# A change to a kernel

A Trainium2 kernel in raw Bass. Each change is traced through the code before it is run; then its result is given, and at the end why.

## The inputs

From the reference program:

~~~python
D_MODEL = 2048
BATCH = 1
SEQ = 256
DEPTH = 1
N_BRANCHES = 3
POOL_WINDOWS = (2, 4, 8, 16)
N_POOL_GROUPS = 4
POOL_DIM = D_MODEL // 2
POOL_GROUP_DIM = POOL_DIM // N_POOL_GROUPS
CONV_DIM = D_MODEL // 2
CONV_WIDTH = 3
N_HEADS = 8
HEAD_DIM = 128
N_KV_HEADS = 2
GROUP = N_HEADS // N_KV_HEADS
ATTN_DIM = N_HEADS * HEAD_DIM
IDX_HEADS = 16
IDX_DIM = 64
TOPK_MAX = 256
Q_BLOCK = 128
NUM_BUCKETS = 32
MAX_EXACT = NUM_BUCKETS // 2
MAX_DISTANCE = 128
BRANCH_DIM = D_MODEL // 2
MLP_HIDDEN = 4 * D_MODEL
NORM_EPS = 1e-6
IN_SPLITS = (POOL_DIM, CONV_DIM, CONV_DIM, CONV_DIM, ATTN_DIM, N_KV_HEADS * HEAD_DIM,
             N_KV_HEADS * HEAD_DIM, IDX_HEADS * IDX_DIM, IDX_DIM, IDX_HEADS)
IN_WIDTH = sum(IN_SPLITS)
CTX_LEN = 256
GRID_W = 64
ATT_W = (3 * D_MODEL) // 4
N_Q_HEADS = ATT_W // HEAD_DIM
N_KV_HEADS_2 = 4
Q_PER_KV = N_Q_HEADS // N_KV_HEADS_2
KV_W = N_KV_HEADS_2 * HEAD_DIM
FNET_W = D_MODEL // 4
N_FNET_GROUPS = 4
FNET_GROUP = FNET_W // N_FNET_GROUPS
def setup_inputs(seed=0):
    out = dict(first_inputs(seed))
    for name, value in second_inputs(seed + 1).items():
        if name != "x":
            out[name + "_2"] = value
    return out
def setup_inputs(seed=0):
    import zlib
    import numpy as np
    out = dict(_drawn_inputs(seed))
    spreads = {}
    factors = {'ctx_2': 5.758,
     'b_ada_2': 8.0,
     'norm_g_2': 8.0,
     'q_norm_g_2': 8.0,
     'k_norm_g_2': 8.0,
     'final_g_2': 5.563}
    for name, (base, spread) in spreads.items():
        noise = np.random.default_rng([zlib.crc32(name.encode()), seed]).standard_normal(out[name].shape)
        drawn = base * np.exp(spread * noise) if base else spread * noise
        out[name] = __import__('jax').numpy.asarray(drawn.astype(out[name].dtype))
    for name, factor in factors.items():
        out[name] = (out[name] * factor).astype(out[name].dtype)
    return out
~~~

## The kernel

This version passes the check below. Parts that the changes do not touch are left out, as marked.

~~~python
import math
from collections import defaultdict
from contextlib import ExitStack
import numpy as np
import concourse.bass as bass
from concourse import mybir
from concourse.alu_op_type import AluOpType as ALU
ACT = mybir.ActivationFunctionType
AX = mybir.AxisListType.X
F32 = mybir.dt.float32
F32R = mybir.dt.float32r
D = 2048
# ... lines 13 to 45 left out
RELEASES = {"copy": 2, "kk": 2, "vw": 2, "pool": 2, "cu": 2, "cc": 2, "cb": 2, "gate": 4, "br": 2, "wo": 2, "up": 2, "dn": 2,
            "qk": 2, "v": 2, "silu": 2, "gate2": 4, "pb": 2, "pa": 2, "o2": 2}
class Job:
    def __init__(self, name, mode, x, w, cols, ep, arg=None, nkt=16, kt0=0, wk0=0, fresh=False):
        self.name, self.mode, self.x, self.cols, self.ep, self.arg = name, mode, x, cols, ep, arg
# ... lines 51 to 59 left out
def job_list(a):
    w_in, w_in2 = a["w_in"][0], a["w_in_2"][0]
    wbr, wg = a["w_branch"][0], a["w_gate"][0]
    def blk(c0):
        return [(c0, 512)]
    jobs = [Job("qi0", "W", "x0", w_in, blk(5632), "copy", fresh=True),
            Job("qi1", "W", "x0", w_in, blk(6144), "copy"),
            Job("kk", "W", "x0", w_in, [(5120, 256), (6656, 64), (6656, 64)], "kk"),
            Job("vw", "T", "x0", w_in, [(5376, 256), (6720, 16)], "vw"),
# ... lines 69 to 99 left out
    def pa(c):
        return [Job(f"pa{c}", "W", "att", a["w_proj_a_2"][0], blk(512 * c), "pa", c, nkt=12, fresh=c == 0)]
    jobs += g2(0) + g2(1) + pa(0) + pa(1) + g2(2) + pa(2) + g2(3) + pa(3)
    jobs += [Job(f"o2{c}", "T", "mg", a["w_out_2"][0], blk(512 * c), "o2", c, fresh=c == 0) for c in range(4)]
    return jobs
def program(nc, a, out, scratch_e, scratch_x):
    ctx = ExitStack()
    with ctx:
        ctx.enter_context(nc.allow_low_precision("float32 values are kept in two exact float32r parts"))
        jobs = job_list(a)
        chunks, of, given = [], {}, [0, 0]
        for i, j in enumerate(jobs):
            of[j.name] = j
            j.pair, j.first = i % 2, len(chunks)
            chunks += [(j, k) for k in range(0, j.nkt, KC)]
            j.end = len(chunks)
            j.before = given[j.pair]
            given[j.pair] += RELEASES[j.ep]
            j.after = given[j.pair]
        NQ = len(chunks)
        ends = {j.end - 1: j for j in jobs}
        ada_after = defaultdict(list)
        n = 0
        for q in (list(range(of["qi1"].first + 2, of["vw"].first, 3)) + list(range(of["pool0"].first, NQ, 3)))[:13] + list(range(of["q0"].first + 2, NQ, 3))[:51]:
            ada_after[q].append(n)
            n += 1
        for q in list(range(of["ga1"].first + 3, NQ, 3))[:31] + [of["ga1"].first + 99]:
            ada_after[q].append(n)
            n += 1
        loads = []
        ada_at = {}
        for q in range(NQ):
            loads.append(("w", q))
            for i in ada_after[q]:
                ada_at[i] = q
                loads.append(("ada", i))
        pe_at, act_at, dve_at = defaultdict(list), defaultdict(list), defaultdict(list)
        def side(table, q, part, *arg):
            table[q].append((part, arg))
        side(pe_at, 5, "vectors_b")
        side(dve_at, 6, "vectors_b", 0)
        side(act_at, 6, "vectors_b")
        side(dve_at, 7, "vectors_b", 1)
        for u in range(2, 8):
            side(pe_at, u - 1, "turn_x", u)
# ... lines 145 to 152 stand in the diff
            side(pe_at, q, "index_dots", u)
            side(act_at, q + 1, "index_relu", u)
            side(dve_at, q + 1 + 2 * (u % 2), "index_sum", u)
        for tt in range(2):
            for r in range(4):
                side(dve_at, of["vw"].end + 25 + 4 * tt + r, "top_rounds", tt, r)
        for g in range(4):
            q = of["vw"].end + 11 + 4 * g
            side(dve_at, q, "pool_window", g)
            side(pe_at, q + 2, "pool_weight", g)
            side(act_at, q + 3, "pool_scale", g)
            side(dve_at, q + 3, "pool_low", g)
        for b in range(2):
            for c in range(4):
                side(dve_at, of[f"cc{b}"].end + 1 + c, "conv_taps", b, c)
        for i in range(4):
            q = of["q1"].end + 2 + 10 * i
            for h in (2 * i, 2 * i + 1):
                side(pe_at, q, "scores1", h)
                side(dve_at, q + 1, "softmax1_max", h)
                side(act_at, q + 1, "softmax1_exp", h)
                side(dve_at, q + 2, "softmax1_scale", h)
                side(pe_at, q + 5, "turn1", h)
                side(act_at, q + 6, "turn1", h)
                side(pe_at, q + 8, "values1", h)
                side(act_at, q + 9, "values1", h)
                side(dve_at, q + 9, "values1", h)
        side(dve_at, 20, "fold_map")
        for j in range(8):
            for f in range(2):
                side(dve_at, ada_at[8 * j + 7] - 2 + f, "ada_quarters", j, f)
        side(pe_at, ada_at[63] + 2, "ada_fold")
        side(dve_at, ada_at[63] + 3, "ada_columns")
        for tt in range(2):
            side(dve_at, of["wo3"].end + tt, "x1_add", tt)
        for tt in range(2):
            q = of["wo0"].first + 3 + 2 * tt
            side(act_at, q, "ctx_square", tt)
            side(dve_at, q, "row_var", 1, tt)
            side(dve_at, q + 1, "row_norm", 1, tt)
            q = of["wo3"].end + 1 + tt
            side(act_at, q, "x1_square", tt)
            side(dve_at, q, "row_var", 2, tt)
            side(dve_at, q + 1, "row_norm", 2, tt)
            q = of["dn33"].end + 1 + tt
            side(dve_at, q, "mlp_add", tt)
            q = of["dn33"].end + 2 + tt
            side(act_at, q, "x2_square", tt)
            side(dve_at, q, "row_var", 3, tt)
            side(dve_at, q + 1, "row_norm", 3, tt)
        for s, q0, n in ((1, of["wo0"].first + 9, 1), (2, of["kc"].first + 6, 2), (3, of["vc"].first + 7, 2)):
            for i in range(8):
                side(pe_at, q0 + i // 4 * (4 // n), "turn_x", 8 * s + i)
                side(act_at, q0 + i // n, "turn_x", 8 * s + i)
                side(dve_at, q0 + i // n, "turn_x", 8 * s + i)
        for s, name in enumerate(("kc", "k", "qq0", "qq1", "qq2")):
            q = of[name].end
            for tt in range(2):
# ... lines 211 to 218 stand in the diff
            for h in (2 * i, 2 * i + 1):
                side(pe_at, q, "scores2", h)
                side(dve_at, q + 1, "softmax2_max", h)
                side(act_at, q + 1, "softmax2_exp", h)
                side(dve_at, q + 1, "softmax2_scale", h)
                side(pe_at, q + 3, "turn2", h)
                side(act_at, q + 4, "turn2", h)
                side(pe_at, q + 6, "values2", h)
                side(dve_at, q + 7, "values2", h)
                side(act_at, q + 7, "values2", h)
        for g in range(4):
            q = of["zb"].end + 2 + 3 * g
            side(pe_at, q, "fourier_t", g)
            side(act_at, q + 1, "fourier_t", g)
            if g:
                side(act_at, q + 1, "fourier_d", g - 1)
            side(pe_at, q + 3, "fourier_d", g)
            dve_at[q + 4].insert(0, ("fourier_d", (g,)))
            if g == 3:
                side(act_at, q + 4, "fourier_d", g)
        top = [(nc.sbuf_base + 63) // 64 * 64]
        def at(name, shape, off, dt=F32):
            return nc.alloc_sbuf_tensor_at(name, shape, dt, offset=off)
        def sb(name, shape, dt=F32):
            size = 4 * int(np.prod(shape[1:]))
            t = at(name, shape, top[0], dt)
            top[0] += (size + 31) // 32 * 32
            return t
        raw = [sb(f"raw{i}", [128, KC, 512]) for i in range(NRAW)]
        def line(shift):
            top[0] += (shift - top[0]) % 256
            return top[0]
        def split_buffers(name, stand):
            w = {"T": [], "W": []}
            for i in range(NSPL):
                o = line(64)
                for mode, shift in (("T", 0), ("W", stand)):
                    w[mode].append(at(f"{name}{mode}{i}", [128, KC, 512], o + shift, F32R))
                top[0] = o + stand + 4 * KC * 512
            return w
        whi, wlo = split_buffers("whi", 64), split_buffers("wlo", 192)
        op0_at = line(64)
        op0h, op0l = sb("op0h", [128, 16, 256], F32R), sb("op0l", [128, 16, 256], F32R)
        op1_at = line(64)
        op1h, op1l = sb("op1h", [128, 16, 256], F32R), sb("op1l", [128, 16, 256], F32R)
        tmp = [sb(f"tmp{i}", [128, 512]) for i in range(6)]
        ident = sb("ident", [128, 128])
        vat = sb("vat", [128, 112])
        vbt = sb("vbt", [128, 114])
        csil = sb("csil", [128, 32])
        abt = sb("abt", [128, 32, 2])
        acol = sb("acol", [128, 16, 2])
        quad = sb("quad", [128, 4])
        a5 = tmp[5]
        gqk = sb("gqk", [128, 2, 128])
        mhalf = sb("mhalf", [128, 4])
        recip = sb("recip", [128, 16])
        stat = sb("stat", [128, 420])
        ss_all = sb("ss_all", [128, 3, 2, 4])
        big = line(64)
        assert big + 72 * 1024 <= nc.sbuf_usable_end, (big, nc.sbuf_usable_end)
        def bg(name, shape, kb, dt=F32):
            return at(name, shape, big + int(kb * 1024), dt)
        qb = bg("qb", [128, 8, 256], 0)
        kt1 = bg("kt1", [128, 2, 256], 8)
        kid = bg("kid", [128, 256], 10)
        v1 = bg("v1", [128, 2, 256], 11)
        wi = bg("wi", [128, 2, 16], 13)
        bt = bg("bt", [128, 8, 256], 14)
        pu = [bg("pu0", [128, 4, 264], 14), bg("pu1", [128, 4, 264], 48)]
        wsum = [bg("wsum0", [128, 2, 264], 18.25), bg("wsum1", [128, 2, 264], 28)]
        sc = bg("sc", [128, 2, 256], 22)
        wk = bg("wk", [128, 2, 256], 24)
        mk = bg("mk", [128, 2, 256], 26)
        mx = bg("mx", [128, 16, 256], 28)
        cu = bg("cu", [128, 4, 256], 32)
        pw = bg("pw", [128, 4, 2, 256], 36)
        junk0 = bg("junk0", [128, 2048], 36)
        cz = bg("cz", [128, 4, 258], 44)
        gt = [bg(f"gt{i}", [128, 4, 256], 44 + 4 * i) for i in range(2)]
# ... lines 299 to 305 stand in the diff
        vsu = bg("vsu", [128, 128], 44)
        erow = bg("erow", [128, 384], 22)
        ktc = bg("ktc", [128, 4, 256], 0)
        vc = bg("vc", [128, 2, 512], 4)
        X = bg("X", [128, 2, 2048], 8)
        macc = bg("macc", [128, 2, 2048], 24)
        hch, hcl = bg("hch", [128, 16, 256], 40, F32R), bg("hcl", [128, 16, 256], 56, F32R)
        g1b = bg("g1b", [128, 2048], 0)
        ctxs = at("ctxs", [128, 2, 2048], op0_at)
        ctxj = at("ctxj", [128, 2048], op0_at + 16384)
        zs = bg("zs", [128, 16, 256], 8)
        qt = bg("qt", [128, 12, 256], 24)
        ktx = bg("ktx", [128, 4, 256], 36)
        vx = bg("vx", [128, 2, 512], 40)
        rct = bg("rct", [128, 2, 512], 44)
        rst = bg("rst", [128, 2, 512], 48)
        ub = bg("ub", [128, 2, 512], 52)
        cst = bg("cst", [128, 2, 256], 56)
        cdt = bg("cdt", [128, 2, 128], 60)
        rot = [bg(f"rot{i}", [128, 512], 61 + 2 * i) for i in range(4)]
        mgh, mgl = bg("mgh", [128, 16, 256], 24, F32R), bg("mgl", [128, 16, 256], 40, F32R)
        ga = [bg(f"ga{i}", [128, 4, 256], 56 + 4 * i) for i in range(2)]
        gb = [bg(f"gb{i}", [128, 4, 256], 64 + 4 * i) for i in range(2)]
        gbc = bg("gbc", [128, 2048], 0)
        X2 = bg("X2", [128, 2, 2048], 8)
        fgb = at("fgb", [128, 2048], op1_at)
        hi_of = {"x0": op0h, "x1": op0h, "x2": op0h, "pool": op1h, "conv": op1h, "mix": op1h, "hid0": op1h, "hid1": op1h, "hid2": op1h,
                 "hid3": op1h, "att": op1h, "four": op1h, "ya": yah, "ctx": hch, "mg": mgh}
        lo_of = {"x0": op0l, "x1": op0l, "x2": op0l, "pool": op1l, "conv": op1l, "mix": op1l, "hid0": op1l, "hid1": op1l, "hid2": op1l,
                 "hid3": op1l, "att": op1l, "four": op1l, "ya": yal, "ctx": hcl, "mg": mgl}
        columns = {}
        used = [0]
        def col(name, n=2):
            if name not in columns:
                columns[name] = used[0]
                used[0] += n
                assert used[0] <= 420
            return stat[:, columns[name]:columns[name] + n]
        bank = [ctx.enter_context(nc.psum_tensor(f"ps{i}", [128, 512], F32)) for i in range(8)]
        def pair_of(job):
            return bank[2 * job.pair], bank[2 * job.pair + 1]
        def half(ps):
            return ps[:, :].rearrange("p (k t) -> p k t", k=2)
        def sem(name):
# ... lines 350 to 361 left out
        s_cm, s_gqk, s_oneh, s_relb, s_pm, s_pw = sem("cm"), sem("gqk"), sem("oneh"), sem("rel_bias"), sem("recip"), sem("pw")
# ... lines 363 to 365 left out
        s_turn, s_turned, s_oper = sem("x_turned"), sem("x_scaled"), sem("x_operand")
        s_skew, s_erow, s_erow_v, s_erow_w, s_bt = sem("bias_copies"), sem("bias_row"), sem("bias_row_read"), sem("bias_row_stored"), sem("bias_table")
# ... lines 368 to 390 left out
        s_fgb, s_o2v, s_o2sq, s_o2g, s_fin, s_fina = (
            sem("final_gain"), sem("x3_rows"), sem("x3_square"), sem("x3_gained"), sem("out_rows0"), sem("out_rows1"))
        s_out = [sem(f"out{i}") for i in range(5)]
        norms = [("x0", 0), ("x0", 1), ("ctx", 0), ("ctx", 1), ("mixed", 0), ("mixed", 1), ("x1", 0), ("x1", 1), ("kc", 0), ("kc", 1),
                 ("mlp", 0), ("mlp", 1), ("x2", 0), ("x2", 1), ("k", 0), ("k", 1), ("qq0", 0), ("qq0", 1), ("qq1", 0), ("qq1", 1),
                 ("qq2", 0), ("qq2", 1), ("x3", 0), ("x3", 1)]
        norm_no = {v: i + 1 for i, v in enumerate(norms)}
        QK = ("kc", "k", "qq0", "qq1", "qq2")
        SILU = ("za0", "za1", "zb", "za2")
        ROWS = ("x0", "ctx", "x1", "x2")
        def norm_col(name, tt):
            w = 4 if name in QK else 1
            c = col(f"n_{name}{tt}", 2 * w)
            return c[:, 0:w], c[:, w:2 * w]
        block = ctx.enter_context(nc.Block())
        @block.sync
        def _(sp):
            def rows_of(x, tt):
                return a[x][0, 128 * tt:128 * tt + 128, :]
            for t in range(2):
                sp.dma_start(x0[:, t, :], rows_of("x", t)).then_inc(s_x[t], 16)
            sp.dma_start(ident[:, :], a["k_ident"]).then_inc(s_ident, 16)
            sp.dma_start(vst[0:64, :], a["norm_gains"].rearrange("l g (r c) -> (l g r) c", c=128)).then_inc(s_va, 16)
            sp.dma_start(vst[64:112, :], a["b_gate"].rearrange("l g (r c) -> (l g r) c", c=128)).then_inc(s_va, 16)
            for i, (kind, m) in enumerate(loads):
                if i == 4:
                    r0 = 0
                    for name, n, pat in (("pool_scale", 8, "l (r c) -> (l r) c"), ("conv_w", 24, "l k (r c) -> (l k r) c"),
                                         ("norm_g_2", 16, "l (r c) -> (l r) c"), ("q_norm_g_2", 1, None), ("k_norm_g_2", 1, None),
                                         ("c_2", 16, "l (r c) -> (l r) c"), ("c_ctx_2", 16, "(r c) -> r c")):
                        sp.dma_start(vsu[r0:r0 + n, :], a[name] if pat is None else a[name].rearrange(pat, c=128)).then_inc(s_vb, 16)
                        r0 += n
                    sp.dma_start(vsu[82:114, :], a["b_ada_2"][:, 0:4096].rearrange("l (r c) -> (l r) c", c=128)).then_inc(s_vb, 16)
                if i >= NRAW:
                    was, mm = loads[i - NRAW]
                    if was == "w":
                        sp.wait_ge(s_lo, mm + 1)
                    else:
                        sp.wait_ge(s_ada, mm + 1)
                if kind == "w":
                    job, k = chunks[m]
                    o = 0
                    for c0, cn in job.cols:
                        sp.dma_start(raw[i % NRAW][:, 0:KC, o:o + cn], job.w[:, k:k + KC, c0:c0 + cn]).then_inc(s_raw[i % NRAW], 16)
                        o += cn
                else:
                    j, k = m // 8, m % 8 * KC
# ... lines 438 to 448 stand in the diff
        landed, fills = {}, [0] * NRAW
        for i, (kind, m) in enumerate(loads):
            fills[i % NRAW] += 16 * (len(chunks[m][0].cols) if kind == "w" else 1)
            landed[kind, m] = (i % NRAW, fills[i % NRAW])
        @block.gpsimd
        def _(pool):
            def rstd(name, tt):
                r = norm_no[name, tt]
                dst = norm_col(name, tt)[1]
                pool.wait_ge(s_var, r)
                pool.tensor_tensor(dst, dst, mhalf[:, 0:dst.shape[-1]], ALU.pow).then_inc(s_rstd, 1)
            def ada_sum(j):
                g = gbc[:, 512 * (j - 8):512 * (j - 7)]
                pool.wait_ge(s_ada, 8 * j + 8)
                pool.partition_all_reduce(tmp[4 + j % 2][:, :], tmp[4 + j % 2][:, :], 128, bass.bass_isa.ReduceOp.add).then_inc(s_adam[j % 2], 1)
                pool.wait_ge(s_a5, 32)
                pool.wait_ge(s_adam[j % 2], 1 + (j - 8) // 2)
                pool.tensor_tensor(g, g, tmp[4 + j % 2][:, :], ALU.add).then_inc(s_adav, 1)
            pool.memset(mhalf[:, :], -0.5).then_inc(s_const, 1)
            pool.wait_ge(s_const, 1)
            rstd("x0", 0)
            rstd("x0", 1)
            pool.wait_ge(s_raw[0], 16)
            pool.dma_start(oneh[0:32, :], a["k_onehot"]).then_inc(s_oneh, 16)
            pool.dma_start(cm[:, :, :], a["k_cm"].rearrange("p (t s) -> p t s", t=2)).then_inc(s_cm, 16)
            pool.dma_start(gqk[:, 0, :], a["q_norm_g_2"].partition_broadcast(128).rearrange("p a n -> p (a n)")).then_inc(s_gqk, 16)
            pool.dma_start(gqk[:, 1, :], a["k_norm_g_2"].partition_broadcast(128).rearrange("p a n -> p (a n)")).then_inc(s_gqk, 16)
            pool.dma_start(recip[:, :], a["k_recip"]).then_inc(s_pm, 16)
            pool.dma_start(a5[0:32, 0:8], a["rel_bias"]).then_inc(s_relb, 16)
            pool.dma_start(pw[:, :, :, :], a["pool_w"].rearrange("l g (c p) d -> p (l g) c d", p=128)).then_inc(s_pw, 16)
            pool.wait_ge(s_erow_v, 1)
            pool.dma_start(bass.AP(scratch_e.tensor, 8 * SKEW, [[384, 8], [1, 384]]), erow[0:8, :]).then_inc(s_erow_w, 16)
            pool.wait_ge(s_pe, of["pool1"].first)
            pool.wait_ge(s_erow_w, 16)
            pool.dma_start(bass.AP(scratch_e.tensor, 0, [[SKEW, 8], [513, 128], [1, 384]]),
                           bass.AP(scratch_e.tensor, 8 * SKEW, [[384, 8], [0, 128], [1, 384]])).then_inc(s_skew, 16)
            pool.wait_ge(s_skew, 16)
            pool.wait_ge(s_pwm, 4)
            pool.dma_start(bt[:, :, :], bass.AP(scratch_e.tensor, 127, [[512, 128], [SKEW, 8], [1, 256]])).then_inc(s_bt, 16)
            pool.wait_ge(s_ya, 8)
            pool.dma_start(g1b[:, :], a["norm_gains"][0, 1:2, :].partition_broadcast(128).rearrange("p a n -> p (a n)")).then_inc(s_g1b, 16)
            for i in range(4):
                t, c = i // 2, 1024 * (i % 2)
                pool.wait_ge(s_pe, of["g20"].first + 8 + 6 * i)
                pool.dma_start(X[:, t, c:c + 1024], a["x"][0, 128 * t:128 * t + 128, c:c + 1024]).then_inc(s_xr, 16)
            for i in range(4):
                t, c = i // 2, 1024 * (i % 2)
                pool.wait_ge(s_pe, of["g23"].end + 2 * i)
# ... lines 497 to 506 left out
            for c in range(4):
                if c >= 2:
                    pool.wait_ge(s_gained, c - 1)
                else:
                    pool.wait_ge(s_pe, of["dn23"].end)
# ... lines 512 to 519 left out
            pool.wait_ge(s_pe, of["vc"].end)
# ... lines 521 to 542 left out
            pool.wait_ge(s_pe, of["pa3"].end)
            pool.dma_start(fgb[:, :], a["final_g_2"].partition_broadcast(128)).then_inc(s_fgb, 16)
            ada_sum(11)
            rstd("x3", 0)
            rstd("x3", 1)
        @block.tensor
        def _(pe):
            def turn_x0(u):
                if u == 1:
                    pe.wait_ge(s_vat, 1)
                if u in (2, 3):
                    pe.wait_ge(s_x0a, 1)
                else:
                    pe.wait_ge(s_x0n, (3, 4, 0, 0, 6, 6, 6, 6)[u])
                if u >= 2:
                    pe.wait_ge(s_oper, u - 1)
                for kt in (2 * u, 2 * u + 1):
                    for tt in range(2):
                        mm = pe.transpose(bank[4 + kt % 4][:, 128 * tt:128 * tt + 128], x0[:, tt, 128 * kt:128 * kt + 128], ident[:, :])
                    mm.then_inc(s_turn0, 1)
            def turn_x(u):
                s, kp = u // 8, u % 8
                if s == 0:
                    turn_x0(u)
                    return
                src = (None, ctxs, macc, macc)[s]
                ps = bank[4 + u % 4]
                if kp == 0:
                    pe.wait_ge(s_rows, 2 * s)
                if kp >= 4:
                    pe.wait_ge(s_turned, u - 11)
                elif kp == 0 and s == 1:
                    pe.wait_ge(s_ya, 8)
                    pe.wait_ge(s_acol, 1)
                elif s == 2:
                    pe.wait_ge(s_turned, u - 11)
                elif kp == 0 and s == 3:
                    pe.wait_ge(s_qkr, 2)
                for i in range(4):
                    kt, tt = 2 * kp + i // 2, i % 2
                    mm = pe.transpose(ps[:, 128 * i:128 * i + 128], src[:, tt, 128 * kt:128 * kt + 128], ident[:, :])
                mm.then_inc(s_turn, 1)
            def vectors_b():
                pe.wait_ge(s_vb, 128)
                pe.transpose(bank[3][:, 128:242], vsu[0:114, :], ident[0:114, 0:114]).then_inc(s_vsu, 1)
# ... lines 588 to 595 stand in the diff
            def index_dots(u):
                tt, par, i = units[u]
                nh, nk = (2, 256) if tt else (4, 128)
                lo, ps = 64 * par, bank[4 + u % 2]
                if u == 0:
                    pe.wait_ge(s_pair[of["qi0"].pair], of["qi0"].after)
                    pe.wait_ge(s_pair[of["qi1"].pair], of["qi1"].after)
                    pe.wait_ge(s_pair[of["kk"].pair], of["kk"].after)
                    pe.wait_ge(s_erow_v, 1)
                if u >= 2:
                    pe.wait_ge(s_idxr, u - 1)
                for j in range(nh):
                    h = par + 2 * (nh * i + j)
                    mm = pe.matmul(ps[:, j * nk:(j + 1) * nk], qb[lo:lo + 64, h // 2, 128 * tt:128 * tt + 128], kid[lo:lo + 64, 0:nk],
                                   start=True, stop=True)
                mm.then_inc(s_idx, 1)
            def pool_weight(g):
                if g == 0:
                    pe.wait_ge(s_pw, 16)
                pe.wait_ge(s_winr, g + 1)
                if g:
                    pe.wait_ge(s_psc, 2 * g)
                for dt in range(2):
                    for ct in range(2):
                        mm = pe.matmul(bank[7][:, 256 * dt:256 * dt + 256], pw[:, g, ct, 128 * dt:128 * dt + 128],
                                       tmp[4][:, 256 * ct:256 * ct + 256], start=ct == 0, stop=ct == 1)
                mm.then_inc(s_pwm, 1)
            def scores1(h):
                ps = bank[4 + h % 2]
                if h == 0:
                    pe.wait_ge(s_pair[of["q0"].pair], of["q0"].after)
                    pe.wait_ge(s_pair[of["q1"].pair], of["q1"].after)
                    pe.wait_ge(s_idxr, 12)
                if h >= 2:
                    pe.wait_ge(s_ya, h - 1)
                pe.matmul(ps[:, 0:128], qb[:, h, 0:128], kt1[:, h // 4, 0:128], start=True, stop=True)
                pe.matmul(ps[:, 128:384], qb[:, h, 128:256], kt1[:, h // 4, 0:256], start=True, stop=True).then_inc(s_sc1, 1)
            def turn1(h):
                ps, p = bank[4 + h % 2], tmp[2 + 2 * (h % 2)]
                pe.wait_ge(s_p1, h + 1)
                for i in range(3):
                    mm = pe.transpose(ps[:, 128 * i:128 * i + 128], p[:, 128 * i:128 * i + 128], ident[:, :])
                mm.then_inc(s_tr1, 1)
            def values1(h):
# ... lines 640 to 645 left out
            def turn_qk(s, tt):
# ... lines 647 to 718 left out
            parts = {"turn_x": turn_x, "vectors_b": vectors_b, "bias_row": bias_row, "ada_fold": ada_fold, "index_dots": index_dots, "pool_weight": pool_weight,
                     "scores1": scores1, "turn1": turn1, "values1": values1, "turn_x": turn_x,
                     "turn_qk": turn_qk, "scores2": scores2, "turn2": turn2, "values2": values2, "fourier_t": fourier_t, "fourier_d": fourier_d}
            def operand_wait(job, k):
                if job.x in ("x0", "ctx", "x1", "x2"):
                    pe.wait_ge(s_oper, 8 * ("x0", "ctx", "x1", "x2").index(job.x) + k // 2 + 1)
# ... lines 725 to 740 left out
            def chunk(q, tts=(0, 1), half=None):
# ... lines 742 to 753 left out
                for kk in range(KC):
                    if q == 0:
                        pe.wait_ge((s_lo0, s_lo)[kk], 1)
                        pe.wait_ge((s_oper0, s_oper)[kk], 1)
                    ka, first, last = job.kt0 + k + kk, k + kk == 0, k + kk == job.nkt - 1
                    if job.mode == "T":
# ... lines 760 to 763 left out
                        for o, tt, c0, c1 in parts_of:
                            rows = slice(tt, 256, 2) if job.name == "ub" else slice(128 * tt, 128 * tt + 128)
                            th, tl = xh[:, ka, rows], xl[:, ka, rows]
                            pe.matmul(o, th, h[:, kk, c0:c1], start=first, stop=False, skip_group_check=True)
                            pe.matmul(o, th, l[:, kk, c0:c1], start=False, stop=False, skip_group_check=True)
                            mm = pe.matmul(o, tl, h[:, kk, c0:c1], start=False, stop=last, skip_group_check=True)
# ... lines 770 to 796 left out
            assert not any(pe_at[q] for q in range(NQ - NSPL, NQ))
            for q in range(NQ - NSPL):
                for name, arg in pe_at[q]:
# ... lines 800 to 807 left out
        def _(act):
# ... lines 809 to 832 left out
            def turn_x(u):
# ... lines 834 to 839 left out
                if kp >= 2:
                    act.wait_ge(s_oper, u - 1)
# ... lines 842 to 890 left out
            def turn_qk(s, tt):
# ... lines 892 to 923 left out
            parts = {"vectors_b": vectors_b, "ctx_square": ctx_square, "x1_square": x1_square, "x2_square": x2_square, "turn_x": turn_x, "index_relu": index_relu,
                     "pool_scale": pool_scale, "softmax1_exp": softmax1_exp,
                     "turn1": turn1, "values1": values1, "scale_qk": scale_qk, "turn_qk": turn_qk, "softmax2_exp": softmax2_exp, "turn2": turn2,
# ... lines 927 to 966 left out
            def ep_br(job, b0, b1):
# ... lines 968 to 970 left out
                if c == 0:
                    act.wait_ge(s_pe, of["b13"].end)
# ... lines 973 to 981 left out
            def ep_up(job, b0, b1):
                blk, c = job.arg
                for i, b in ((0, b0), (1, b1)):
# ... lines 985 to 989 left out
                    elif u == 0:
                        act.wait_ge(s_oper, 24)
                    act.activation(tmp[2 + u % 4][:, :], b[:, :], ACT.Relu).then_inc(s_pair[job.pair], 1)
                for i in range(2):
                    u, k = 8 * blk + 2 * c + i, 4 * c + 2 * i
                    if u == 0:
                        act.wait_ge(s_pe, of["wo3"].end)
                    elif c == 0 and i == 0:
                        act.wait_ge(s_pe, of[f"dn{blk - 1}3"].end)
# ... lines 999 to 1028 left out
                dst = {"vc": vc, "vx": vx, "ub": ub}[job.arg]
                for tt, b in ((0, b0), (1, b1)):
                    act.activation(dst[:, tt, :], b[:, :], ACT.Copy).then_inc(s_pair[job.pair], 1)
            def ep_silu(job, b0, b1):
                if job.arg == 0:
                    act.wait_ge(s_xw, 16)
                for i, b in ((0, b0), (1, b1)):
                    k = job.arg + 2 * i
                    act.activation(zs[:, k:k + 2, :], half(b), ACT.Sigmoid).then_inc(s_sig, 1)
            def ep_gate2(job, b0, b1):
                which, c = job.arg
                buf = (ga if which == "a" else gb)[c % 2]
                if c >= 2:
                    act.wait_ge(s_mg, 2 * c - 2)
                else:
                    act.wait_ge(s_four, 4)
                    act.wait_ge(s_rot, 10)
                    act.wait_ge(s_qkt, 10)
                for m in range(4):
                    b = (b0, b1)[m // 2]
                    act.activation(buf[:, m, :], b[:, 256 * (m % 2):256 * (m % 2) + 256], ACT.Sigmoid).then_inc(s_pair[job.pair], 1)
            def ep_pa(job, b0, b1):
                c = job.arg
                for i in range(2):
                    k = 4 * c + 2 * i
                    if k == 0:
                        act.wait_ge(s_av2, 12)
                        act.wait_ge(s_ft, 4)
                    act.wait_ge(s_mgv, 2 * c + i + 1)
                    act.activation(mgh[:, k:k + 2, :], ga[c % 2][:, 2 * i:2 * i + 2, :], ACT.Copy).then_inc(s_mghi, 1)
            def ep_o2(job, b0, b1):
                c = job.arg
                for tt in range(2):
                    if c == 3 and tt == 1:
                        for i in range(2):
                            act.wait_ge(s_o2v, 8 + i)
                            act.activation(tmp[3][:, 256 * i:256 * i + 256], X2[:, 1, 1536 + 256 * i:1792 + 256 * i], ACT.Square,
                                           accum_out=col("x3_halves")[:, i:i + 1]).then_inc(s_o2sq, 1)
                        break
                    act.wait_ge(s_o2v, 2 * c + tt + 1)
                    act.activation(tmp[2 * (c % 2) + tt][:, :], X2[:, tt, 512 * c:512 * c + 512], ACT.Square,
                                   accum_out=ss_all[:, 2, tt, c:c + 1]).then_inc(s_o2sq, 1)
                if c == 3:
                    act.wait_ge(s_rstd, norm_no["x3", 1])
# ... lines 1073 to 1078 stand in the diff
                act.wait_ge(s_x[t], 16)
                if t:
                    act.wait_ge(s_sumsq, 1)
                act.activation(junk0[:, 0:1024], x0[:, t, 0:1024], ACT.Square, accum_out=col("x0_parts")[:, t:t + 1]).then_inc(s_sumsq, 1)
            for i in range(3):
                high(i)
                if i == 0:
                    act.wait_ge(s_vat, 1)
                turn_x(i)
                if i == 1:
                    act.wait_ge(s_rstd, 2)
                    x = x0[:, 1, 512:1024]
                    act.activation(x, x, ACT.Copy, scale=norm_col("x0", 1)[1]).then_inc(s_x0a, 1)
            for q in range(NQ):
                for name, arg in act_at[q]:
                    parts[name](*arg)
                if q + AHEAD < NQ:
                    high(q + AHEAD)
                if q in ends and ends[q].ep in eps:
                    if q < NQ - 1:
                        act.wait_ge(s_pe, q + 1)
                    eps[ends[q].ep](ends[q], *pair_of(ends[q]))
        @block.vector
        def _(v):
            own = Steps(s_dve)
            def low_first(kk):
                v.wait_ge(s_hi, 1)
                v.tensor_tensor(wlo["W"][0][:, kk, :], raw[0][:, kk, :], whi["W"][0][:, kk, :].bitcast(F32), ALU.subtract).then_inc((s_lo0, s_lo)[kk], 1)
            def low(q):
                job = chunks[q][0]
                x, h = raw[landed["w", q][0]][:, :, 0:job.n], whi[job.mode][q % NSPL][:, :, 0:job.n]
                v.wait_ge(s_hi, q + 1)
                v.tensor_tensor(wlo[job.mode][q % NSPL][:, :, 0:job.n], x, h.bitcast(F32), ALU.subtract).then_inc(s_lo, 1)
            summed = [0, 0]
            def ada(i):
                j, k0 = i // 8, i % 8 * KC
                vecs = 2 if j < 8 else 1
                acc = (tmp[0], tmp[1]) if j < 8 else (tmp[4 + j % 2],)
                b, n = landed["ada", i]
                if k0 == 0 and j in (8, 9):
                    v.wait_ge(s_att, 12)
                    v.wait_ge(s_four, 4)
                    v.wait_ge(s_fd, 4)
                elif k0 == 0 and j >= 10:
# ... lines 1123 to 1134 left out
                                v.wait_ge(own.sem, summed[f])
                            op = v.scalar_tensor_tensor(o, w, c, o, ALU.mult, ALU.add)
                        if kk == KC - 1 and f == vecs - 1:
                            op.then_inc(s_ada, 1)
                        else:
                            op.then_inc(own.sem, own.up())
                            summed[f] = own.n
            def variance(name, tt, n):
                ss, rs = norm_col(name, tt)
                v.tensor_scalar(rs, ss, 1.0 / n, EPS, ALU.mult, ALU.add).then_inc(s_var, 1)
            def row_var(s, tt):
                v.wait_ge(s_sumsq, 2 * s + tt + 1)
                variance(ROWS[s], tt, D)
            def row_norm(s, tt):
                src, dst = ((x0, x0), (ctxs, ctxs), (X, macc), (X, macc))[s]
                v.wait_ge(s_rstd, norm_no[ROWS[s], tt])
                v.tensor_scalar(dst[:, tt, :], src[:, tt, :], norm_col(ROWS[s], tt)[1], None, ALU.mult).then_inc(s_rows, 1)
            def low_x0(u, j):
                k = 2 * u + j
                v.wait_ge(s_x0hi, k + 1)
                i = v.scalar_tensor_tensor(op0l[:, k, :], bank[4 + k % 4][:, 0:256], vat[:, k:k + 1], op0h[:, k, :].bitcast(F32), ALU.mult, ALU.subtract)
                if j:
                    i.then_inc(s_oper, 1)
                elif u == 0:
                    i.then_inc(s_oper0, 1)
            def turn_x(u):
                if u < 8:
                    low_x0(u, 0)
                    low_x0(u, 1)
                    return
                s, k = u // 8, 2 * (u % 8)
                h, l, x = (op0h, hch)[s == 1][:, k:k + 2, :], (op0l, hcl)[s == 1][:, k:k + 2, :], half(tmp[2 + u % 2])
                if u == 8:
                    v.wait_ge(s_pe, of["b23"].end)
                v.wait_ge(s_turned, u - 7)
                v.tensor_copy(h, x).then_inc(own.sem, own.up())
                v.wait_ge(own.sem, own.n)
                v.tensor_tensor(l, x, h.bitcast(F32), ALU.subtract).then_inc(s_oper, 1)
            def vectors_b(step):
                if step == 0:
                    v.wait_ge(s_vsu, 1)
                    v.tensor_copy(vbt[:, :], bank[3][:, 128:242]).then_inc(s_vbt, 1)
                else:
                    v.wait_ge(s_csig, 1)
                    v.tensor_tensor(csil[:, :], csil[:, :], vbt[:, 50:82], ALU.mult).then_inc(s_csil, 1)
# ... lines 1180 to 1186 stand in the diff
                s, first = sc[:, tt, 0:nk], u in (0, 8)
                if u == 0:
                    v.wait_ge(s_erow_w, 16)
                    v.wait_ge(s_pair[of["vw"].pair], of["vw"].after)
                v.wait_ge(s_idxr, u + 1)
                for j in range(nh):
                    h = par + 2 * (nh * i + j)
                    r, w = tmp[2 + u % 2][:, j * nk:(j + 1) * nk], wi[:, tt, h:h + 1]
                    if j:
                        v.wait_ge(own.sem, own.n)
                    elif not first:
                        v.wait_ge(s_idxs, u)
                    if first and j == 0:
                        op = v.tensor_scalar(s, r, w, None, ALU.mult)
                    else:
                        op = v.scalar_tensor_tensor(s, r, w, s, ALU.mult, ALU.add)
                    if j == nh - 1:
                        op.then_inc(s_idxs, 1)
                    else:
                        op.then_inc(own.sem, own.up())
            def top_rounds(tt, r):
                nk = 128 * (tt + 1)
                s, w, m, c = sc[:, tt, 0:nk], wk[:, tt, 0:nk], mk[:, tt, 0:nk], cm[:, tt, 0:nk]
                if r == 0:
                    v.wait_ge(s_cm, 16)
                    v.wait_ge(s_idxs, 12)
                    v.tensor_tensor(s, s, c, ALU.add).then_inc(own.sem, own.up())
                for e in range(2):
                    m8 = col(f"top{tt}{r}{e}", 8)
                    i, o = (s, w) if e == 0 else (w, s)
                    v.wait_ge(own.sem, own.n)
                    v.max(m8, i).then_inc(own.sem, own.up())
                    v.wait_ge(own.sem, own.n)
                    v.match_replace(o, m8, i, -3e38).then_inc(own.sem, own.up())
                if r == 3:
                    v.wait_ge(own.sem, own.n)
                    v.tensor_scalar(m, s, -2e38, BIG, ALU.is_le, ALU.mult).then_inc(own.sem, own.up())
                    v.wait_ge(own.sem, own.n)
                    v.scalar_tensor_tensor(m, m, -BIG, c, ALU.add, ALU.add).then_inc(s_mk, 1)
            def pool_window(g):
                w, job = 2 << g, of[f"pool{g // 2}"]
                u = pu[g // 2][:, 2 * (g % 2):2 * (g % 2) + 2, :]
                if g == 0:
                    v.wait_ge(s_pm, 16)
# ... lines 1231 to 1387 left out
            parts = {"vectors_b": vectors_b, "bias_row": bias_row, "index_sum": index_sum, "top_rounds": top_rounds, "pool_window": pool_window, "pool_low": pool_low, "conv_taps": conv_taps,
# ... lines 1389 to 1542 left out
            def ep_o2_last(job, b0, b1):
# ... lines 1544 to 1567 left out
                v.tensor_scalar(x, y[:, :], rs, None, ALU.mult).then_inc(s_fin, 1)
                v.tensor_scalar(X2[:, 0, 0:1536], X2[:, 0, 0:1536], rs, None, ALU.mult).then_inc(s_fin, 1)
# ... lines 1570 to 1574 left out
                v.wait_ge(s_pe, job.end)
# ... lines 1576 to 1580 left out
                v.tensor_scalar(X2[:, 1, 1536:2048], tmp[1][:, :], rs, None, ALU.mult).then_inc(s_fin, 1)
                v.tensor_scalar(X2[:, 1, 768:1536], X2[:, 1, 768:1536], rs, None, ALU.mult).then_inc(s_fin, 1)
            eps = {"copy": ep_copy, "vw": ep_vw, "cc": ep_cc, "cb": ep_cb, "br": ep_br, "wo": ep_wo, "up": ep_up, "dn": ep_dn, "qk": ep_qk,
# ... lines 1584 to 1591 left out
            def x0_norm(tt, c0, c1):
                x = x0[:, tt, c0:c1]
# ... lines 1594 to 1614 left out
            for q in range(NQ):
                for name, arg in dve_at[q]:
# ... lines 1617 to 1645 left out
~~~

## The check

Each version is built for the chip and then run in the instruction-level simulator with its race detector on. The run must end, and the outputs must be finite and agree with the reference within bounds. A version can fail by a data race, a semaphore race, a deadlock, NaN or inf, wrong values, a read of memory that it has not written, or a refusal by the build. The simulator fills memory that was never written with NaN and refuses most reads of bytes that still belong to an earlier tile.

## Change 1, to the kernel above

~~~diff
--- before.py
+++ after.py
@@ -145,8 +145,8 @@
         for u in range(3, 8):
             side(act_at, u - 2, "turn_x", u)
             side(dve_at, u - 2, "turn_x", u)
-        side(pe_at, 7, "bias_row")
-        side(dve_at, 8, "bias_row")
+        side(pe_at, of["vw"].end + 1, "bias_row")
+        side(dve_at, of["vw"].end + 2, "bias_row")
         units = [(1, par, i) for par in range(2) for i in range(4)] + [(0, par, i) for par in range(2) for i in range(2)]
         for u in range(12):
             q = of["vw"].end + 1 + 4 * (u // 2)
@@ -211,8 +211,8 @@
                 side(act_at, q + tt, "scale_qk", s, tt)
                 if s:
                     side(dve_at, q + tt, "rotate", s, tt)
-                side(pe_at, q + (7 if s == 3 else 5), "turn_qk", s, tt)
-                side(act_at, q + (7 if s == 3 else 5), "turn_qk", s, tt)
+                side(pe_at, q + (7 if s == 3 else 6 if s == 4 else 5), "turn_qk", s, tt)
+                side(act_at, q + (7 if s == 3 else 6 if s == 4 else 5), "turn_qk", s, tt)
         heads2 = [of["za0"].first + 6, of["qq1"].first + 5, of["za1"].end, of["zb"].first + 1, of["ga0"].first + 3, of["ga0"].first + 10]
         for i in range(6):
             q = heads2[i]
@@ -299,7 +299,7 @@
         x0 = bg("x0", [128, 2, 2048], 52)
         yah, yal = bg("yah", [128, 8, 256], 52, F32R), bg("yal", [128, 8, 256], 60, F32R)
         cm = bg("cm", [128, 2, 256], 68)
-        oneh = bg("oneh", [128, 384], 70)
+        oneh = bg("oneh", [128, 384], 30.25)
         vst = bg("vst", [128, 128], 71.5)
         quart = bg("quart", [128, 8, 2, 16], 70.5)
         foldm = bg("foldm", [128, 128], 71.5)
@@ -438,11 +438,8 @@
                     wa = a["w_ada_2"][0].rearrange("(k p) n -> p k n", p=128)
                     sp.dma_start(raw[i % NRAW][:, :, :], wa[:, k:k + KC, 512 * j:512 * j + 512]).then_inc(s_raw[i % NRAW], 16)
             rows = out[0].rearrange("(t p) n -> p t n", p=128)
-            for i, (tt, c0, c1) in enumerate(((0, 1536, 2048), (0, 0, 1536), (1, 1536, 2048), (1, 0, 768), (1, 768, 1536))):
-                if i == 3:
-                    sp.wait_ge(s_fina, 1)
-                else:
-                    sp.wait_ge(s_fin, (1, 2, 3, 0, 4)[i])
+            for i, (tt, c0, c1) in enumerate(((0, 1536, 2048), (0, 0, 1536), (1, 1536, 2048), (1, 768, 1536))):
+                sp.wait_ge(s_fin, i + 1)
                 sp.dma_start(rows[:, tt, c0:c1], X2[:, tt, c0:c1]).then_inc(s_out[i], 16)
             for i in range(5):
                 sp.wait_ge(s_out[i], 16)
@@ -588,8 +585,7 @@
             def bias_row():
                 pe.wait_ge(s_oneh, 16)
                 pe.wait_ge(s_relb, 16)
-                pe.wait_ge(s_oper, 8)
-                pe.matmul(bank[4][0:8, 0:384], a5[0:32, 0:8], oneh[0:32, :], start=True, stop=True).then_inc(s_erow, 1)
+                pe.matmul(bank[7][0:8, 0:384], a5[0:32, 0:8], oneh[0:32, :], start=True, stop=True).then_inc(s_erow, 1)
             def ada_fold():
                 pe.wait_ge(s_adaq, 16)
                 pe.matmul(bank[6][:, 0:256], foldm[:, :], quart[:, :, :, :], start=True, stop=True).then_inc(s_adaf, 1)
@@ -1073,6 +1069,8 @@
                     act.wait_ge(s_o2g, 6)
                     x = X2[:, 1, 0:768]
                     act.activation(x, x, ACT.Copy, scale=norm_col("x3", 1)[1]).then_inc(s_fina, 1)
+                    act.wait_ge(s_fina, 1)
+                    act.dma_start(out[0, 128:256, 0:768], x).then_inc(s_out[4], 16)
             eps = {"copy": ep_copy, "kk": ep_kk, "vw": ep_vw, "pool": ep_pool, "cu": ep_cu, "cb": ep_cb, "gate": ep_gate, "br": ep_br,
                    "wo": ep_wo, "up": ep_up, "dn": ep_dn, "qk": ep_qk, "v": ep_v, "silu": ep_silu, "gate2": ep_gate2, "pa": ep_pa, "o2": ep_o2}
             for t in range(2):
@@ -1180,7 +1178,7 @@
                     v.wait_ge(s_csil, 1)
             def bias_row():
                 v.wait_ge(s_erow, 1)
-                v.tensor_copy(erow[0:8, :], bank[4][0:8, 0:384]).then_inc(s_erow_v, 1)
+                v.tensor_copy(erow[0:8, :], bank[7][0:8, 0:384]).then_inc(s_erow_v, 1)
             def index_sum(u):
                 tt, par, i = units[u]
                 nh, nk = (2, 256) if tt else (4, 128)
~~~

### Trace

1. The hunks, in order.
 - Schedule tables: `bias_row` moves from PE slot 7 / DVE slot 8 to `of["vw"].end + 1` / `+ 2`.
 - `turn_qk` for s = 4 moves from `q + 5` to `q + 6`, on PE and ACT alike.
 - `oneh` moves from offset 70 KiB to 30.25 KiB.
 - SP's output loop goes from five stores to four, waiting on `s_fin` 1 to 4.
 - PE `bias_row` drops `pe.wait_ge(s_oper, 8)` and writes bank 7 instead of bank 4.
 - ACT's last epilogue waits on `s_fina`, then issues the store of out rows 128:256, columns 0:768, on `s_out[4]`.
 - DVE `bias_row` reads bank 7.

2. Does `oneh` at its new place meet another buffer? It holds 384 floats, 1.5 KiB, so 30.25 to 31.75. `wsum1` starts at 28 and holds 2 × 264 × 4 = 2112 bytes, ending at 30.0625. `wk` ends at 26 and `mk` at 28, `cu` starts at 32, `junk0` at 36, `vsu` at 44. `mx` covers 28 to 44 and belongs to the mixed branches, after pool and conv. `X` (8 to 24) and `macc` (24 to 40) come later still. The only reader is `bias_row`, behind `pe.wait_ge(s_oneh, 16)`, and the DMA writes through the same name. Leaving 70 KiB also matters: `quart` at 70.5 to 71.5 is written from `ada_at[7] - 2` on, and a later-read `oneh` there could have been overwritten. No overlap arises among the printed early writers.

3. Is the `rel_bias` source alive until the later read? It sits in `a5`, which is `tmp[5]`, rows 0:32, columns 0:8. Through `vw`, the printed side parts use `tmp[0]` and `tmp[1]` (`ada`, j < 8); index work uses `tmp[2 + u % 2]`. In the printed lines, pool work uses `tmp[4]`, from `vw.end + 11`. `ada_sum` and odd j of 9 or more touch `tmp[5]` much later. The epilogues of `kk` and `vw` are left out, so any use there cannot be settled. No printed line overwrites it.

4. The removed wait: can the matmul overwrite bank 7 while x0 transposes are still read from it? `turn_x0` uses `bank[4 + kt % 4]`, so bank 7 holds kt 3, 7, 11, 15. The last reader is DVE `low_x0(7, 1)`, whose increment brings `s_oper` to 8. PE's `operand_wait` on "x0" waits for `s_oper >= k // 2 + 1`; `qi0` has chunks k = 0, 2, ..., 14, and k = 14 requires 8. That chunk precedes `vw.end + 1` on PE. ACT's read of kt 15 precedes through `s_x0hi`, which DVE waits on before its own. The order the deleted line gave is thus already on PE.

5. Who touches bank 7 next? `pool_weight(0)`, at PE slot `vw.end + 13`. Before it, `index_dots(0)` executes `pe.wait_ge(s_erow_v, 1)`, which DVE increments with its copy of bank 7. `ada_fold` uses bank 6, `index_dots` banks 4 and 5, jobs before `o23` banks 0 to 3. Bank 4's earlier users have finished likewise through `s_oper`. A bank conflict is excluded here; the Trainium skill's PSUM page makes bank and quadrant the unit that must be kept apart, and the semaphore keeps it.

6. That same wait raises a deadlock question. At `pe_at[vw.end + 1]` the list begins with `bias_row`, then `index_dots(0)`, since the bias line is registered first. PE therefore issues the matmul, then stops at `s_erow_v >= 1` until DVE reaches slot `vw.end + 2`. PE has by then finished chunks 0 to `vw.end`, so `s_pe` is `vw.end + 1`. DVE must complete its slot `vw.end + 1`, including whatever `low` it performs there. ACT's prelude runs `high(0..2)`, which makes `AHEAD` 3; `high(vw.end + 4)` reuses the buffer of chunk `vw.end + 4 - NSPL`. With `NSPL` 4 that chunk is `vw.end`, already done. With 3 it would be the blocked chunk, and whether DVE needs that particular `high` depends on its own lookahead. `NSPL` and the DVE loop are left out, so the cycle cannot be shown from printed lines; it remains the main doubt.

7. Epilogues do not add to it: those of `vw` need `s_pe >= vw.end`, which holds. The `s_pair` waits of `index_dots(0)` concern `qi0`, `qi1`, `kk`, all ended earlier. On DVE at `vw.end + 2`, `bias_row` precedes `index_sum(0)`, which waits for `s_erow_w >= 16`. Pool does that store after `s_erow_v`, behind only loads and x0 `rstd` already served. So the wait that protects `erow` at 22 KiB against `sc` is met, in the right order. Pool's next waits, `s_pe >= pool1.first` and `s_pwm >= 4`, come later and need nothing from Pool that is stuck behind them: `s_pw` and `s_pm` were issued before `s_erow_v`.

8. `turn_qk` for s = 4: both engines shift together, both tt. Its consumers are `scores2` of heads 8 to 11 at `ga0.first + 3` and `+ 10`, and ACT's `s_qkt >= 10` in `ep_gate2`. The jobs between `qq2` and `ga0` and the `turn_qk` bodies are left out; one slot later alters no printed count, and the relative order against neighbours cannot be checked.

9. Output stores. DVE's four printed `s_fin` increments follow the order (0, 1536:2048), (0, 0:1536), (1, 1536:2048), (1, 768:1536). The new list has exactly that order with waits 1, 2, 3, 4 and semaphores `s_out[0..3]`. The fifth range, row tile 1 columns 0:768, is written by ACT with `s_fina`; ACT then waits `s_fina >= 1`, which covers completion before the DMA reads. Shapes match: [128, 768] on both sides, rows 128:256. The Trainium skill's DMA page allows a plain copy issued from ACT. `s_out[4]` has that one producer, and SP still waits for all five at 16. Ranges are disjoint and cover 2048 columns on both row tiles.

10. Weighing. Buffers, bank 7 and the stores close on printed lines. The riskiest new access is the bank 7 matmul without its own `s_oper` wait, closed by `operand_wait` at k = 14 and afterwards by `pe.wait_ge(s_erow_v, 1)`. The remaining risk is PE stalling one slot ahead of DVE, a hang only if the split ring is too shallow; nothing printed establishes that. The forecast is that the version passes.

Verdict before the run: it passes the check (chance of passing: 75 in 100).

### Result

The version passed the check. It also gave the right result on a Trainium2 chip.

## Why change 1 passed

A near version failed with a data race:

~~~text
RaceCondition: Single-core race (core 0)
WRITE(quart_118) without proper synchronization with prior op WRITE(oneh_116) that updates s_oneh to 16, but this WRITE only waited on s_oneh >= 0. The prior op is SDMA packets on SWDGE queue 0 (qPoolDynamic) engines 0,1,2,3,4,5,6,7,8,9,10,11,12,13,14,15 (#0 on engine 0).
Prior Instruction I-1938 :  PL DMACopy wait:S[s_raw0]>=16 out=[dt.float32@oneh_116_set:[[384, 32], [1, 384]]] in=[dt.float32@in_k_onehot_set:[[384, 32], [1, 384]]] queue=qPoolDynamic mode=Copy oob_is_err=True cce_op=AluOpType.bypass single_packet=False ant_dge_precooked=False  update:S[s_oneh]+=16
[cut]
~~~

From that version to this one:

~~~diff
--- before.py
+++ after.py
@@ -300,5 +300,5 @@
         yah, yal = bg("yah", [128, 8, 256], 52, F32R), bg("yal", [128, 8, 256], 60, F32R)
         cm = bg("cm", [128, 2, 256], 68)
-        oneh = bg("oneh", [128, 384], 70)
+        oneh = bg("oneh", [128, 384], 30.25)
         vst = bg("vst", [128, 128], 71.5)
         quart = bg("quart", [128, 8, 2, 16], 70.5)
~~~

The weak place is the late read of `oneh`. Its table is loaded by a Pool DMA and read by the `bias_row` matmul, which moves from PE slot 7 to `of["vw"].end + 1`. At 70 KiB, `oneh` (1.5 KiB, to 71.5) shares 70.5 to 71.5 with `quart`.

In the version before the change, DVE ran `v.wait_ge(s_erow, 1)` at slot 8. The matmul behind it waits on `s_oneh`, so later DVE writes came after both the load and the read. Moving that wait to `of["vw"].end + 2` removes the order for any `quart` write issued earlier.

The near version shows this. Its message names the `oneh` DMA (I-1938) and a `quart` write that waited only on `s_oneh >= 0`. The rule, from the message, is that an engine's write to bytes that an earlier DMA writes needs synchronization with that DMA, such as a wait on its semaphore. The second instruction is cut off and the `quart` writers' bodies are left out. A write at or near `fold_map` (DVE slot 20) is likely; it cannot be in `ada_quarters`, whose first slot, `ada_at[7] - 2`, is `of["pool0"].first + 4` and so lies behind the moved wait on DVE.

The line `oneh = bg("oneh", [128, 384], 30.25)` ends the overlap: 30.25 to 31.75 lies after `wsum1` (ends 30.0625) and before `cu` (32).

The trace in hindsight. The forecast was right. Step 2 decided it: it computed the free gap and saw that a later-read `oneh` at 70 KiB could be overwritten by `quart`, which is the near version's fault. Step 10 then omitted that access and called the bank 7 matmul the riskiest.

One clause of step 2 is false: that `quart` is written only from `ada_at[7] - 2` on. That slot is `of["pool0"].first + 4`, at least two DVE slots after the moved `v.wait_ge(s_erow, 1)`, so a first write there would have been ordered. The near version's race shows an earlier `quart` write.

Steps 3, 6 and 8 leaned on left-out lines: the `kk` and `vw` epilogues, `NSPL` with the DVE loop, and the `turn_qk` bodies. Step 9 took the range of the first `s_fin` increment, written to `x`, from lines not printed.

The result settles, for this version, that the PE stall at `s_erow_v` is no deadlock, that `tmp[5]` survives until the read, and that the outputs are right.

To carry over. When a read is moved later in a kernel with hand-placed buffers, check which buffers share the bytes of its operand, and whether the moved wait was also what ordered their writers.
